# A change to a kernel

A Trainium2 kernel in Tile. Each change is traced through the code before it is run; then its result is given, and at the end why.

## The inputs

From the reference program:

~~~python
D_MODEL = 1024
BATCH = 1
SEQ = 512
DEPTH = 2
DEC_BATCH = 8
DEC_SEQ = 8
PAST_LEN = 4096
PAGE_SIZE = 128
N_AB = (DEPTH + 1) // 2
N_C = DEPTH // 2
RMS_EPS = 1e-6
LN_EPS = 1e-5
RET_HEADS = 4
RET_DK = 128
RET_DV = 128
RET_WIDTH = RET_HEADS * RET_DV
RET_CHUNK = 128
ROPE_BASE = 10000.0
GM_GROUPS = 4
GM_GROUP_DIM = 128
GM_WIDTH = GM_GROUPS * GM_GROUP_DIM
GM_CHUNK = 128
AB_SPLITS = [RET_HEADS * RET_DK, 2 * RET_HEADS * RET_DK, 2 * RET_HEADS * RET_DK + RET_WIDTH,
             2 * RET_HEADS * RET_DK + 2 * RET_WIDTH, 2 * RET_HEADS * RET_DK + 2 * RET_WIDTH + GM_WIDTH]
AB_IN = 2 * RET_HEADS * RET_DK + 2 * RET_WIDTH + 2 * GM_WIDTH
AB_OUT = RET_WIDTH + GM_WIDTH
SWA_HEADS = 16
SWA_KV_HEADS = 2
SWA_HD = 64
SWA_GROUP = SWA_HEADS // SWA_KV_HEADS
WINDOW = 128
SWA_SPLITS = [SWA_HEADS * SWA_HD, (SWA_HEADS + SWA_KV_HEADS) * SWA_HD]
SWA_IN = (SWA_HEADS + 2 * SWA_KV_HEADS) * SWA_HD
SWA_OUT = SWA_HEADS * SWA_HD
D_FF = 4 * D_MODEL
def setup_inputs(seed: int = 0) -> dict:
    key = jax.random.key(seed)
    ks = jax.random.split(key, 24)
    f32 = jnp.float32
    nrm = lambda k, shape, scale: jax.random.normal(k, shape, f32) * scale
    return {
        "x_prompt": nrm(ks[0], (BATCH, SEQ, D_MODEL), 1.0),
        "x_sample": nrm(ks[1], (DEC_BATCH, DEC_SEQ, D_MODEL), 1.0),
        "state_ret": nrm(ks[2], (N_AB, DEC_BATCH, RET_HEADS, RET_DK, RET_DV), 1.0),
        "cache_swa_k": nrm(ks[3], (N_C, DEC_BATCH, WINDOW, SWA_KV_HEADS, SWA_HD), 1.0),
        "cache_swa_v": nrm(ks[4], (N_C, DEC_BATCH, WINDOW, SWA_KV_HEADS, SWA_HD), 1.0),
        "norm_mix": 1.0 + nrm(ks[5], (DEPTH, D_MODEL), 0.05),
        "norm_mlp": 1.0 + nrm(ks[6], (DEPTH, D_MODEL), 0.05),
        "norm_final": 1.0 + nrm(ks[7], (D_MODEL,), 0.05),
        "ab_w_in": nrm(ks[8], (N_AB, D_MODEL, AB_IN), D_MODEL ** -0.5),
        "ab_w_s": nrm(ks[9], (N_AB, GM_GROUPS, GM_CHUNK, GM_CHUNK), GM_CHUNK ** -0.5),
        "ab_b_s": 1.0 + nrm(ks[10], (N_AB, GM_GROUPS, GM_CHUNK), 0.1),
        "ab_ln_g": 1.0 + nrm(ks[11], (N_AB, GM_GROUPS, GM_GROUP_DIM), 0.05),
        "ab_ln_b": nrm(ks[12], (N_AB, GM_GROUPS, GM_GROUP_DIM), 0.05),
        "ab_w_o": nrm(ks[13], (N_AB, AB_OUT, D_MODEL), AB_OUT ** -0.5),
        "swa_w_qkv": nrm(ks[14], (N_C, D_MODEL, SWA_IN), D_MODEL ** -0.5),
        "swa_b_qkv": nrm(ks[15], (N_C, SWA_IN), 0.02),
        "swa_sinks": nrm(ks[16], (N_C, SWA_HEADS), 0.5),
        "swa_w_o": nrm(ks[17], (N_C, SWA_OUT, D_MODEL), SWA_OUT ** -0.5),
        "swa_b_o": nrm(ks[18], (N_C, D_MODEL), 0.02),
        "mlp_w_up": nrm(ks[19], (DEPTH, D_MODEL, D_FF), D_MODEL ** -0.5),
        "mlp_w_down": nrm(ks[20], (DEPTH, D_FF, D_MODEL), D_FF ** -0.5),
    }
def setup_inputs(seed=0):
    import zlib
    import numpy as np
    out = dict(_drawn_inputs(seed))
    spreads = {}
    factors = {'swa_sinks': 8.0, 'swa_b_o': 4.74}
    for name, (base, spread) in spreads.items():
        noise = np.random.default_rng([zlib.crc32(name.encode()), seed]).standard_normal(out[name].shape)
        drawn = base * np.exp(spread * noise) if base else spread * noise
        out[name] = __import__('jax').numpy.asarray(drawn.astype(out[name].dtype))
    for name, factor in factors.items():
        out[name] = (out[name] * factor).astype(out[name].dtype)
    return out
~~~

## The kernel

This version passes the check below. Parts that the changes do not touch are left out, as marked.

~~~python
from contextlib import ExitStack
import numpy as np
import concourse.bacc as bacc
import concourse.bass as bass
import concourse.tile as tile
from concourse import mybir
from concourse.bass_utils import run_bass_kernel_spmd
from concourse._compat import with_exitstack
F32 = mybir.dt.float32
F32R = mybir.dt.float32r
AF = mybir.ActivationFunctionType
ALU = mybir.AluOpType
AX = mybir.AxisListType
PSUM = bass.MemoryType.PSUM
P = 128
D = 1024
KC = D // P
NP = 512
NS = 64
T = NP + NS
TH = T // 2
NB = NP // P
# ... lines 23 to 25 left out
W = 128
FB = 16
# ... lines 28 to 64 left out
    same = (t[None, :] // DL == t[:, None] // DL) & (ds >= 0)
# ... lines 66 to 70 left out
def consts1():
# ... lines 72 to 74 left out
    band = (rel >= 0) & (rel <= W)
# ... lines 76 to 88 left out
COL = {"mix0": 0, "mlp0": 8, "mix1": 16, "mlp1": 24, "fin": 32, "b_o": 40, "b_qkv": 48, "sink_s": 58}
NCOL = 59
@with_exitstack
def hybrid_step(ctx: ExitStack, tc: tile.TileContext, a, o):
    nc = tc.nc
    keep = ctx.enter_context(tc.tile_pool(name="keep", bufs=1))
    wp = ctx.enter_context(tc.tile_pool(name="wp", bufs=3))
    ps = ctx.enter_context(tc.tile_pool(name="ps", bufs=2, space=PSUM))
# ... lines 97 to 101 left out
        return ps.tile([P, 2, 512], F32, name="acc", tag="acc", bufs=2)
    def m_tile(name="m"):
        return ps.tile([P, 512], F32, name=name, tag="m", bufs=4)
# ... lines 105 to 109 left out
    nc.scalar.copy(out=warm, in_=eps_r)
# ... lines 111 to 121 left out
    ident = keep.tile([P, P], F32, name="ident")
# ... lines 123 to 146 left out
    def split_into(src, hi, lo):
        nc.scalar.copy(out=hi, in_=src)
        nc.vector.tensor_tensor(out=lo, in0=src, in1=hi.bitcast(F32), op=ALU.subtract)
    def load_to(n):
        while len(raws) < min(n, len(order)):
            raw = wp.tile([P, 1024], F32, name="raw", tag="raw", bufs=3)
            nc.sync.dma_start(out=raw, in_=order[len(raws)].rearrange("p k c -> p (k c)"))
            raws.append(raw)
    def split_to(n):
        load_to(n)
        while len(parts) < min(n, len(order)):
            hi = wp.tile([P, 1024], F32R, name="whi", tag="whi", bufs=3)
            lo = wp.tile([P, 1024], F32R, name="wlo", tag="wlo", bufs=3)
            split_into(raws[len(parts)], hi, lo)
            parts.append((hi, lo))
# ... lines 162 to 167 left out
    def block(outs, w, x, sides, start, stop):
        for si, (w_, x_) in enumerate(((w[0], x[0]), (w[0], x[1]), (w[1], x[0]))):
            for hf, out in zip(sides, outs):
                nc.tensor.matmul(out, lhsT=w_, rhs=x_[:, half(hf)], start=(start and si == 0), stop=(stop and si == 2))
    def cut(piece, k):
        return [w[:, (k % 8) * P:(k % 8 + 1) * P] for w in piece]
    def gemm(xs, outs=None, sides=(0, 1), mid=None):
        n = len(xs)
        view = None
        if outs is None:
            acc = acc_tile()
# ... lines 179 to 186 stand in the diff
    due = {}
    def later(d, fn):
        due.setdefault(slot[0] + d, []).append(fn)
    def stages():
        for fn in due.pop(slot[0], []):
            fn()
        slot[0] += 1
    def drain():
        while due:
            stages()
    def chunk(xs, evac):
        evac(gemm(xs))
        stages()
    def newton(x, r0, out):
        nc.vector.tensor_tensor(out=x, in0=x, in1=r0, op=ALU.mult)
        nc.vector.tensor_scalar(out=x, in0=x, scalar1=-0.5, scalar2=1.5, op0=ALU.mult, op1=ALU.add)
        nc.vector.tensor_tensor(out=out, in0=x, in1=r0, op=ALU.mult)
    def mean_rsqrt(ones_r, sq, out, temp):
        hi, lo = temp("sqh", F32R), temp("sql", F32R)
        split_into(sq, hi, lo)
        r0, x = temp("rs0"), temp("rsx")
        for hf in range(2):
            ms = m_tile("ms")
            nc.tensor.matmul(ms[:, 0:TH], lhsT=ones_r, rhs=hi[:, half(hf)], start=True, stop=False)
            nc.tensor.matmul(ms[:, 0:TH], lhsT=ones_r, rhs=lo[:, half(hf)], start=False, stop=True)
            nc.scalar.activation(out=r0[:, half(hf)], in_=ms[:, 0:TH], func=AF.Abs_reciprocal_sqrt, bias=eps_r)
            nc.vector.scalar_tensor_tensor(out=x[:, half(hf)], in0=ms[:, 0:TH], scalar=RMS_EPS, in1=r0[:, half(hf)],
                                           op0=ALU.add, op1=ALU.mult)
        newton(x, r0, out)
    class Norm:
        def __init__(self, gcol):
            self.gcol, self.xs, self.ssq = gcol, [], None
        def chunk(self, c):
            self.operands(c)
            self.square(c)
        def operands(self, c):
            g = cols[:, self.gcol + c:self.gcol + c + 1]
            hi = keep.tile([P, T], F32R, name="xhi", tag="xhi", bufs=KC)
            lo = keep.tile([P, T], F32R, name="xlo", tag="xlo", bufs=KC)
# ... lines 226 to 229 left out
        def square(self, c):
            if c == 0:
                self.ssq = ks("ssq")
                nc.scalar.activation(out=self.ssq, in_=h[c], func=AF.Square)
            else:
                sq = ks("sq")
                nc.scalar.activation(out=sq, in_=h[c], func=AF.Square)
                nc.gpsimd.tensor_tensor(out=self.ssq, in0=self.ssq, in1=sq, op=ALU.add)
        def finish(self):
# ... lines 239 to 241 left out
    def add_residual(dc, view, bias=None):
# ... lines 243 to 247 left out
    def mlp(norm, nxt):
        with tc.tile_pool(name="mlp", bufs=2) as mp:
            for fb in range(2):
                acts = []
                def up(view):
# ... lines 253 to 255 left out
                    hi = mp.tile([P, T], F32R, name="ahi", tag="ahi", bufs=FB)
                    lo = mp.tile([P, T], F32R, name="alo", tag="alo", bufs=FB)
# ... lines 258 to 262 left out
                for fc in range(FB):
                    view = gemm(norm.xs)
# ... lines 265 to 274 left out
    def last_block(acts, mp):
        def finish(hf, ssq, last, ys):
# ... lines 277 to 280 left out
            nc.scalar.activation(out=r0, in_=ms[:, 0:TH], func=AF.Abs_reciprocal_sqrt, bias=eps_r)
            nc.vector.scalar_tensor_tensor(out=x, in0=ms[:, 0:TH], scalar=RMS_EPS, in1=r0, op0=ALU.add, op1=ALU.mult)
            newton(x, r0, r)
            for c in range(KC):
                (nc.gpsimd if c % 4 == 3 else nc.vector).tensor_tensor(out=ys[c // 2][:, c % 2, :],
                                                                       in0=ys[c // 2][:, c % 2, :], in1=r, op=ALU.mult)
                if c % 2:
                    (nc.sync if c % 4 == 1 else nc.scalar).dma_start(out=o["y"][hf, :, c - 1:c + 1], in_=ys[c // 2])
        for hf in range(2):
            ys, ssq, sq = [], None, None
            for dc in range(KC):
                out = m_tile("dn")[:, 0:TH]
                gemm(acts, [out], [hf])
                stages()
                hv = h[dc][:, half(hf)]
                nc.vector.tensor_tensor(out=hv, in0=out, in1=hv, op=ALU.add)
                sq = ks("sqf")[:, 0:TH]
# ... lines 298 to 300 left out
                elif dc < KC - 1:
                    nc.gpsimd.tensor_tensor(out=ssq, in0=ssq, in1=sq, op=ALU.add)
                if dc % 2 == 0:
                    ys.append(mp.tile([P, 2, TH], F32, name="y", tag="y", bufs=4))
                nc.scalar.activation(out=ys[-1][:, dc % 2, :], in_=hv, func=AF.Copy,
                                     scale=cols[:, COL["fin"] + dc:COL["fin"] + dc + 1])
            later(0, lambda hf=hf, ssq=ssq, sq=sq, ys=ys: finish(hf, ssq, sq, ys))
        drain()
    def mixer0(norm, nxt):
        with tc.tile_pool(name="mx0", bufs=2) as mp:
            def w(name, dt=F32):
                return mp.tile([P, T], dt, name=name, tag="w", bufs=NW)
            def con(name):
                off, wd = C0W[name]
                return cst[:, off:off + wd]
# ... lines 316 to 321 stand in the diff
                    split_into(first[c // 2], hi, lo)
                for j in range(2):
# ... lines 324 to 333 stand in the diff
            nc.sync.dma_start(out=sinr, in_=a["rot"][1])
            cst = mp.tile([P, C0.shape[1]], F32, name="cst", bufs=1)
            nc.sync.dma_start(out=cst, in_=a["c0"])
            ones_v = mp.tile([P, P], F32R, name="ones_v", bufs=1)
            nc.gpsimd.tensor_scalar(out=ones_v, in0=ones_d, scalar1=float(D // P), scalar2=None, op0=ALU.mult)
            eps_l = mp.tile([P, 1], F32, name="eps_l", bufs=1)
            nc.gpsimd.memset(eps_l, LN_EPS)
            outs = [None] * KC
            def keep_out(k, src):
                hi, lo = w("ohi", F32R), w("olo", F32R)
                split_into(src, hi, lo)
                outs[k] = (hi, lo)
            def rotary(view, out):
                t1, t2 = w("t1"), w("t2")
                nc.vector.tensor_tensor(out=halves(t1), in0=view, in1=halves(cosr), op=ALU.mult)
                nc.vector.tensor_tensor(out=halves(t2[0:64]), in0=view[64:128], in1=halves(sinr[64:128]), op=ALU.mult)
                nc.vector.tensor_tensor(out=halves(t2[64:128]), in0=view[0:64], in1=halves(sinr[0:64]), op=ALU.mult)
                nc.gpsimd.tensor_tensor(out=out, in0=t1, in1=t2, op=ALU.add)
            def to_tokens(src):
                tp, tq = m_tile("tp"), m_tile("tq")
                for n in range(NB):
                    nc.tensor.transpose(out=tp[:, n * P:(n + 1) * P], in_=src[:, n * P:(n + 1) * P], identity=ident)
                nc.tensor.transpose(out=tq[0:NS, 0:P], in_=src[:, NP:T], identity=ident)
                return tp, tq
            vts, kts, kTs, qTs, s0s, ons = {}, {}, {}, {}, {}, {}
            def v_out(hd, view):
                vz = w("vz")
                if isinstance(view, list):
                    for hf in range(2):
                        nc.vector.tensor_tensor(out=vz[:, half(hf)], in0=view[hf][:, 0:TH], in1=norm.rstd[:, half(hf)],
                                                op=ALU.mult)
                else:
                    nc.vector.tensor_tensor(out=halves(vz), in0=view, in1=rv, op=ALU.mult)
                def tokens():
                    tp, tq = to_tokens(vz)
                    vt = w("vt")[:, 0:NP].rearrange("p (n c) -> p n c", n=NB)
                    nc.scalar.copy(out=vt, in_=tp)
                    vs = mp.tile([NS, P], F32, name="vs", tag="vs")
                    nc.scalar.copy(out=vs, in_=tq[0:NS, 0:P])
                    vm = mp.tile([NS, DB, P], F32, name="vm", bufs=1)
                    nc.gpsimd.tensor_tensor(out=vm, in0=vs[:, None, :].broadcast_to([NS, DB, P]),
                                            in1=con("blk")[0:NS, :, None].broadcast_to([NS, DB, P]), op=ALU.mult)
                    vts[hd] = vt, vs, vm
                later(1, tokens)
            def k_out(hd, view):
                kT = kTs[hd] = w("kT")
                rotary(view, kT)
                def tokens():
                    tp, tq = to_tokens(kT)
# ... lines 383 to 385 left out
                    nc.scalar.activation(out=ks_, in_=tq[0:NS, 0:P], func=AF.Copy,
                                         scale=con("kdecs")[0:NS, hd:hd + 1])
                    kts[hd] = kt, ks_
                later(1, tokens)
            def q_out(hd, view):
                s0 = s0s[hd] = mp.tile([P, DB, P], F32, name="s0", tag="s0")
                nc.sync.dma_start(out=s0, in_=a["s0"][hd])
                qT = qTs[hd] = w("qT")
                rotary(view, qT)
                qd = w("qd")
                dec = con("qdec")[:, hd * (P + NS):(hd + 1) * (P + NS)]
                nc.gpsimd.tensor_tensor(out=qd[:, 0:NP].rearrange("p (n i) -> p n i", n=NB),
                                        in0=qT[:, 0:NP].rearrange("p (n i) -> p n i", n=NB),
                                        in1=dec[:, None, 0:P].broadcast_to([P, NB, P]), op=ALU.mult)
                nc.gpsimd.tensor_tensor(out=qd[:, NP:T], in0=qT[:, NP:T], in1=dec[:, P:P + NS], op=ALU.mult)
                later(1, lambda: scores(hd, qd))
            def scores(hd, qd):
# ... lines 403 to 409 left out
                kv = m_tile("kv")
# ... lines 411 to 428 left out
            def mix(hd, qd, sd, sds, st):
# ... lines 430 to 446 left out
                for hf in range(2):
# ... lines 448 to 450 left out
                    nc.vector.scalar_tensor_tensor(out=s0[:, bs, :].rearrange("p b v -> p (b v)"),
                                                   in0=s0[:, bs, :].rearrange("p b v -> p (b v)"),
                                                   scalar=g8, in1=kvs, op0=ALU.mult, op1=ALU.add)
                nc.sync.dma_start(out=o["ret_s"][:, hd].rearrange("b d v -> d b v"), in_=s0)
                osq = w("osq")
                nc.scalar.activation(out=osq, in_=oT, func=AF.Square)
                def normalise():
                    ro = w("ro")
                    mean_rsqrt(ones_v, osq, ro, w)
                    nc.gpsimd.tensor_tensor(out=oT, in0=oT, in1=ro, op=ALU.mult)
                    ons[hd] = oT
                later(1, normalise)
            def gate_out(hd, view):
                gz = w("gz")
                nc.vector.tensor_tensor(out=halves(gz), in0=view, in1=rv, op=ALU.mult)
                nc.scalar.activation(out=gz, in_=gz, func=AF.Silu)
                nc.vector.tensor_tensor(out=gz, in0=gz, in1=ons[hd], op=ALU.mult)
                keep_out(hd, gz)
            oms = {}
            def gv_out(g, view):
                gz = w("gvz")
                nc.vector.tensor_tensor(out=halves(gz), in0=view, in1=rv, op=ALU.mult)
                nc.scalar.activation(out=gz, in_=gz, func=AF.Gelu)
                later(1, lambda: layernorm(g, gz))
            def layernorm(g, gz):
                tp, tq = to_tokens(gz)
                blocks = [(P, tp[:, n * P:(n + 1) * P]) for n in range(NB)] + [(NS, tq[0:NS, 0:P])]
                mv = mp.tile([P, NB + 1, 2], F32, name="mv", tag="mv")
                nc.gpsimd.memset(mv, 1.0)
                for n, (rows_, src) in enumerate(blocks):
                    bst = mp.tile([P, 6], F32, name="bst", tag="bst", bufs=4)
                    nc.vector.bn_stats(out=bst[0:rows_], in_=src)
                    nc.vector.bn_aggr(out=mv[0:rows_, n, :], in_=bst[0:rows_])
                var = mv[:, :, 1]
                r0, x, rl = (mp.tile([P, NB + 1], F32, name=n_, tag=n_) for n_ in ("rl0", "rlx", "rl"))
# ... lines 486 to 492 stand in the diff
                gs = slice(g * P, (g + 1) * P)
                for rows_, ns_ in ((P, slice(0, NB)), (NS, slice(NB, NB + 1))):
                    k = ns_.stop - ns_.start
                    v_ = gvn[0:rows_, ns_, :]
                    nc.gpsimd.tensor_tensor(out=v_, in0=v_, in1=ln_g[0:rows_, None, gs].broadcast_to([rows_, k, P]),
                                            op=ALU.mult)
# ... lines 499 to 505 stand in the diff
                for n in range(NB):
                    nc.tensor.matmul(mx[:, n * P:(n + 1) * P], lhsT=gvn[:, n, :], rhs=wst[:, g, :],
                                     start=True, stop=True)
                nc.tensor.matmul(mxs[:, 0:NS], lhsT=gvn[0:NS, NB, :], rhs=ws8[:, g, :], start=True, stop=True)
                om = oms[g] = w("om")
                nc.vector.tensor_tensor(out=om[:, 0:NP].rearrange("p (n i) -> p n i", n=NB),
                                        in0=mx.rearrange("p (n i) -> p n i", n=NB),
                                        in1=b_s[:, None, gs].broadcast_to([P, NB, P]), op=ALU.add)
                nc.vector.tensor_tensor(out=om[:, NP:T].rearrange("p (b l) -> p b l", b=DB),
                                        in0=mxs[:, 0:NS].rearrange("p (b l) -> p b l", b=DB),
                                        in1=b_s[:, None, g * P:g * P + DL].broadcast_to([P, DB, DL]), op=ALU.add)
            def u_out(g, view):
                gu = w("gu")
                nc.vector.tensor_tensor(out=halves(gu), in0=view, in1=rv, op=ALU.mult)
# ... lines 520 to 527 stand in the diff
            stages()
            chunk(xs, lambda v: q_out(0, v))
            rows = mp.tile([P, 3 * 512], F32, name="rows", bufs=1)
            nc.sync.dma_start(out=rows, in_=a["rows"].partition_broadcast(P))
            ln_g, ln_b, b_s = (rows[:, i * 512:(i + 1) * 512] for i in range(3))
            wst = mp.tile([P, NH, P], F32, name="wst", bufs=1)
            nc.sync.dma_start(out=wst, in_=a["wst"])
            ws8 = mp.tile([NS, NH, NS], F32, name="ws8", bufs=1)
            nc.sync.dma_start(out=ws8, in_=a["ws8"])
            nc.gpsimd.tensor_tensor(out=wst, in0=wst, in1=con("tri")[:, None, :].broadcast_to([P, NH, P]),
                                    op=ALU.mult)
            nc.gpsimd.tensor_tensor(out=ws8, in0=ws8,
                                    in1=con("tris")[0:NS, None, :].broadcast_to([NS, NH, NS]), op=ALU.mult)
            chunk(xs, lambda v: k_out(1, v))
            chunk(xs, lambda v: q_out(1, v))
            for hd in (2, 3):
                chunk(xs, lambda v: v_out(hd, v))
                chunk(xs, lambda v: k_out(hd, v))
                chunk(xs, lambda v: q_out(hd, v))
            for g in range(4):
                chunk(xs, lambda v: gv_out(g, v))
            for hd in range(4):
                chunk(xs, lambda v: gate_out(hd, v))
            for g in range(4):
                chunk(xs, lambda v: u_out(g, v))
            drain()
            for dc in range(KC):
                add_residual(dc, gemm(outs))
                nxt.chunk(dc)
    def mixer1(norm, nxt):
        with tc.tile_pool(name="mx1", bufs=2) as mp:
            def w(name, dt=F32):
                return mp.tile([P, T], dt, name=name, tag="w", bufs=NW1)
            def con(name):
                off, wd = C1W[name]
                return cst[:, off:off + wd]
            cst = mp.tile([P, C1.shape[1]], F32, name="cst1", bufs=1)
            nc.sync.dma_start(out=cst, in_=a["c1"])
            sinks = mp.tile([P, 16], F32, name="sinks", bufs=1)
# ... lines 567 to 572 left out
            xs = norm.xs
# ... lines 574 to 578 left out
            view = gemm(xs)
# ... lines 580 to 582 left out
            kst = [[w(f"k{part}{kv}", F32R)[:, 0:NP] for part in "hl"] for kv in range(2)]
            for kv, kr in enumerate(rows_of):
                for ds_ in rows_of:
                    nc.scalar.copy(out=kst[kv][0][ds_], in_=kT[kr, 0:NP])
                own = kst[kv][0].bitcast(F32)
                for ds_ in rows_of:
                    nc.gpsimd.tensor_tensor(out=kst[kv][1][ds_], in0=kT[kr, 0:NP], in1=own[kr], op=ALU.subtract)
            vt = w("vt")[:, 0:NP].rearrange("p (n c) -> p n c", n=NB)
            kvs = mp.tile([NS, 2, P], F32, name="kvs", bufs=1)
            vs = kvs[:, 0, :]
            def v_out(view):
                vT = scaled(view)
                nc.scalar.activation(out=vT, in_=vT, func=AF.Identity, bias=bq[:, 9:10])
                def tokens():
                    tp, tq = m_tile("tp1"), m_tile("tq1")
                    for n in range(NB):
                        nc.tensor.transpose(out=tp[:, n * P:(n + 1) * P], in_=vT[:, n * P:(n + 1) * P], identity=ident)
                    nc.tensor.transpose(out=tq[0:NS, 0:P], in_=vT[:, NP:T], identity=ident)
                    nc.tensor.transpose(out=tq[0:NS, P:2 * P], in_=kT[:, NP:T], identity=ident)
                    nc.tensor.transpose(out=tq[:, 2 * P:3 * P], in_=kT[:, NP - P:NP], identity=ident)
                    nc.scalar.copy(out=vt, in_=tp)
                    nc.scalar.copy(out=kvs, in_=tq[0:NS, 0:2 * P])
                    klast = mp.tile([P, P], F32, name="klast", bufs=1)
                    nc.vector.tensor_copy(out=klast, in_=tq[:, 2 * P:3 * P])
                    nc.sync.dma_start(out=o["ck_p"], in_=klast)
                    nc.sync.dma_start(out=o["cv_p"], in_=vt[:, NB - 1, :])
                    for b in range(DB):
                        nc.sync.dma_start(out=o["ck_s"][b, W - DL:W, :], in_=kvs[b * DL:(b + 1) * DL, 1, :])
                        nc.sync.dma_start(out=o["cv_s"][b, W - DL:W, :], in_=kvs[b * DL:(b + 1) * DL, 0, :])
                later(1, tokens)
            chunk(xs, v_out)
            qs = mp.tile([P, DB, KC, DL], F32, name="qs", bufs=1)
            outs = [None] * KC
            ss, pts = {}, {}
            def get_out(c):
                if outs[c] is None:
                    if c < LATE:
                        outs[c] = w("ohi", F32R), w("olo", F32R)
# ... lines 621 to 629 stand in the diff
                    nc.scalar.activation(out=s[:, n, cut_:], in_=s[:, n, cut_:], func=AF.Exp, bias=nm[:, n:n + 1],
                                         accum_out=den[:, n:n + 1])
                es = mp.tile([P, cnt], F32, name="es", tag=tag + "e", bufs=3)
                nc.scalar.activation(out=es, in_=nm, func=AF.Exp, bias=sink)
                nc.vector.tensor_tensor(out=den, in0=den, in1=es, op=ALU.add)
                nc.vector.reciprocal(out=den, in_=den)
                lo = 0
                while lo < cnt:
                    hi = lo + 1
# ... lines 639 to 646 stand in the diff
                nc.scalar.activation(out=qs[:, :, c, :], in_=z[:, NP:T].rearrange("p (b l) -> p b l", b=DB),
                                     func=AF.Identity, bias=bq8[:, c:c + 1], scale=SCALE_S)
                qf = z[:, 0:NP]
                nc.scalar.activation(out=qf, in_=qf, func=AF.Identity, bias=bq8[:, c:c + 1], scale=SCALE_S)
                q = [w(f"q{kv}", F32R)[:, 0:NP] for kv in range(2)]
                for kv in range(2):
                    rs, other = rows_of[kv], rows_of[1 - kv]
# ... lines 654 to 698 stand in the diff
                for n in range(NB):
                    for hf in range(0 if n else 1, 2):
                        for kv in range(2):
                            nc.tensor.matmul(op_[rows_of[kv], n * P:(n + 1) * P],
                                             lhsT=vt[:, n - 1 + hf, rows_of[kv]], rhs=pt[kv][:, n, hf, :],
# ... lines 704 to 709 stand in the diff
                spn = m_tile("spn")
                for b in range(DB):
                    for kv in range(2):
                        rs = rows_of[kv]
                        q = qs[rs, b].rearrange("p g l -> p (g l)")
                        nc.tensor.matmul(spc[b // 4][rs, (b % 4) * W:(b % 4 + 1) * W], lhsT=q,
                                         rhs=samp["ck"][b // 4][rs, b % 4, :], start=True, stop=True,
                                         skip_group_check=True)
                        nc.tensor.matmul(spn[rs, b * NS:(b + 1) * NS], lhsT=q, rhs=kT[rs, NP:T],
                                         start=True, stop=True, skip_group_check=True)
                sink = cols[:, COL["sink_s"]:COL["sink_s"] + 1]
# ... lines 721 to 727 stand in the diff
                        out=s[:, :, W:W + NS], in0=spn[:, hf * 256:(hf + 1) * 256].rearrange("p (b t) -> p b t", b=4),
# ... lines 729 to 735 stand in the diff
                for hf in range(2):
                    s = samp["s"][hf]
                    pT = mp.tile([P, 4, 2, P], F32, name="pTS", tag="pT", bufs=3)
                    for j in range(2):
                        tp = m_tile("tpS")
                        for i in range(2):
                            b = 2 * j + i
                            nc.tensor.transpose(out=tp[:, i * 256:i * 256 + P], in_=s[:, b, 0:W], identity=ident)
                            nc.tensor.transpose(out=tp[0:NS, i * 256 + P:(i + 1) * 256], in_=s[:, b, W:W + NS],
                                                identity=ident)
                        tv = tp.rearrange("p (b h i) -> p b h i", b=2, h=2)
                        nc.vector.tensor_copy(out=pT[:, 2 * j:2 * j + 2, 0, :], in_=tv[:, :, 0, :])
                        nc.scalar.copy(out=pT[0:NS, 2 * j:2 * j + 2, 1, :], in_=tv[0:NS, :, 1, :])
                    samp["pT"].append(pT)
            def sample_values():
                op_ = m_tile("opS")
                for b in range(DB):
                    pT, cv = samp["pT"][b // 4], samp["cv"][b // 4]
                    for part in range(2):
                        for rs in rows_of:
                            nc.tensor.matmul(op_[rs, b * 64:(b + 1) * 64],
                                             lhsT=vs[:, rs] if part else cv[:, b % 4, rs],
                                             rhs=pT[0:NS, b % 4, 1, rs] if part else pT[:, b % 4, 0, rs],
                                             start=(part == 0), stop=(part == 1), skip_group_check=True)
                ov = op_.rearrange("p (b g l) -> p g b l", b=DB, g=KC)
                for c in range(KC):
                    hi, lo = get_out(c)
# ... lines 763 to 770 stand in the diff
                        bs = slice(hf * 4, (hf + 1) * 4)
                        for n_, src in (("ck", a["ckT"][:, bs]), ("cv", a["cache_v"][bs].rearrange("b w c -> w b c"))):
# ... lines 773 to 806 stand in the diff
                    view = accs[dc][:, :, 0:TH]
                else:
                    view = gemm(outs)
                add_residual(dc, view, cols[:, COL["b_o"] + dc:COL["b_o"] + dc + 1])
                nxt.chunk(dc)
    n_mix0, n_mlp0, n_mix1, n_mlp1 = (Norm(COL[n]) for n in ("mix0", "mlp0", "mix1", "mlp1"))
    mixer0(n_mix0, n_mlp0)
# ... lines 814 to 816 left out
OUTS = {
    "y": (2, P, KC, TH),
# ... lines 819 to 826 left out
def layouts(i):
    def chunks(w):
        r, c = w.shape
        return w.reshape(r // P, P, c // P, P).transpose(2, 1, 0, 3)
    def down(w):
        return w.reshape(2, 2, 8, P, KC, P).transpose(0, 4, 1, 3, 2, 5)
# ... lines 833 to 841 left out
    sinks = i["swa_sinks"][0]
# ... lines 843 to 889 left out
~~~

## The check

Each version is built for the chip and then run in the instruction-level simulator with its race detector on. The run must end, and the outputs must be finite and agree with the reference within bounds. A version can fail by a data race, a semaphore race, a deadlock, NaN or inf, wrong values, a read of memory that it has not written, or a refusal by the build. The simulator fills memory that was never written with NaN and refuses most reads of bytes that still belong to an earlier tile. Tile gives a tile its slot at its first write; tiles of one tag take their slots in the order in which the code first writes them, while other ready work may be reordered; a deadlock over slots is found when the kernel is built.

## Change 1, to the kernel above

~~~diff
--- before.py
+++ after.py
@@ -179,8 +179,8 @@
             outs, view = [acc[:, hf, 0:TH] for hf in range(2)], acc[:, :, 0:TH]
         got = pieces(n // 8)
         for k in range(n):
-            if mid and mid[0] == k:
-                mid[1]()
+            for fn in (mid or {}).get(k, ()):
+                fn()
             block(outs, cut(got[k // 8], k), xs[k], sides, k == 0, k == n - 1)
         return view
     slot = [0]
@@ -316,6 +316,8 @@
             accs = [acc_tile() for _ in range(2)]
             for c in range(KC):
                 norm.operands(c)
+                if c:
+                    norm.square(c - 1)
                 if c % 2 == 0:
                     hi = wp.tile([P, 512], F32R, name="whf", tag="whi", bufs=3)
                     lo = wp.tile([P, 512], F32R, name="wlf", tag="wlo", bufs=3)
@@ -324,10 +326,10 @@
                     ws = slice((c % 2) * 256 + j * P, (c % 2) * 256 + (j + 1) * P)
                     block([accs[j][:, hf, 0:TH] for hf in range(2)], (hi[:, ws], lo[:, ws]), norm.xs[c], (0, 1),
                           c == 0, c == KC - 1)
-                norm.square(c)
+            norm.square(KC - 1)
             xs = norm.xs
             v1 = [m_tile("v1") for _ in range(2)]
-            gemm(xs, [t[:, 0:TH] for t in v1], mid=(3, norm.finish))
+            gemm(xs, [t[:, 0:TH] for t in v1], mid={3: [norm.finish]})
             rv = norm.rv
             cosr, sinr = w("cosr"), w("sinr")
             nc.sync.dma_start(out=cosr, in_=a["rot"][0])
@@ -486,7 +488,7 @@
                 nc.scalar.activation(out=r0, in_=var, func=AF.Abs_reciprocal_sqrt, bias=eps_l)
                 nc.vector.scalar_tensor_tensor(out=x, in0=var, scalar=LN_EPS, in1=r0, op0=ALU.add, op1=ALU.mult)
                 newton(x, r0, rl)
-                gvn = mp.tile([P, NB + 1, P], F32, name="gvn", tag="gvn")
+                gvn = mp.tile([P, NB + 1, P], F32, name="gvn", tag="gvn", bufs=3)
                 for n, (rows_, src) in enumerate(blocks):
                     nc.vector.tensor_scalar(out=gvn[0:rows_, n, :], in0=src, scalar1=mv[0:rows_, n, 0:1],
                                             scalar2=rl[0:rows_, n:n + 1], op0=ALU.subtract, op1=ALU.mult)
@@ -499,7 +501,7 @@
                     nc.gpsimd.tensor_tensor(out=v_, in0=v_, in1=ln_b[0:rows_, None, gs].broadcast_to([rows_, k, P]),
                                             op=ALU.add)
                 nc.sync.dma_start(out=o["gm"][:, gs], in_=gvn[0:NS, NB, :])
-                later(1, lambda: spatial(g, gvn))
+                later(2, lambda: spatial(g, gvn))
             def spatial(g, gvn):
                 gs = slice(g * P, (g + 1) * P)
                 mx, mxs = m_tile("mx"), m_tile("mxs")
@@ -520,8 +522,8 @@
                 nc.scalar.activation(out=gu, in_=gu, func=AF.Gelu)
                 nc.vector.tensor_tensor(out=gu, in0=gu, in1=oms[g], op=ALU.mult)
                 keep_out(4 + g, gu)
+            v_out(0, accs[0][:, :, 0:TH])
             nc.vector.tensor_tensor(out=cosr, in0=cosr, in1=norm.rstd, op=ALU.mult)
-            v_out(0, accs[0][:, :, 0:TH])
             nc.vector.tensor_tensor(out=sinr, in0=sinr, in1=norm.rstd, op=ALU.mult)
             k_out(0, accs[1][:, :, 0:TH])
             v_out(1, v1)
@@ -621,9 +623,9 @@
                     else:
                         outs[c] = tuple(keep.tile([P, T], F32R, name="o" + t, tag=t, bufs=KC) for t in ("xhi", "xlo"))
                 return outs[c]
-            def softmax(s, m, cuts, sink, tag):
+            def softmax(s, m, cuts, sink, tag, eng):
                 cnt = len(cuts)
-                nm = mp.tile([P, cnt], F32, name="nmax", tag=tag + "n", bufs=3)
+                nm = mp.tile([P, cnt], F32, name="nmax", tag=tag + "n", bufs=4)
                 nc.vector.tensor_scalar(out=nm, in0=m, scalar1=-1.0, scalar2=None, op0=ALU.mult)
                 den = mp.tile([P, cnt], F32, name="den", tag=tag + "d", bufs=3)
                 for n, cut_ in enumerate(cuts):
@@ -639,8 +641,7 @@
                     while hi < cnt and cuts[hi] == cuts[lo]:
                         hi += 1
                     v_ = s[:, lo:hi, cuts[lo]:]
-                    nc.gpsimd.tensor_tensor(out=v_, in0=v_, in1=den[:, lo:hi, None].broadcast_to(list(v_.shape)),
-                                            op=ALU.mult)
+                    eng.tensor_tensor(out=v_, in0=v_, in1=den[:, lo:hi, None].broadcast_to(list(v_.shape)), op=ALU.mult)
                     lo = hi
             def q_out(c, view):
                 z = scaled(view)
@@ -654,45 +655,43 @@
                     nc.scalar.copy(out=q[kv][rs], in_=qf[rs])
                     nc.gpsimd.tensor_tensor(out=q[kv][other], in0=qf[rs], in1=q[kv].bitcast(F32)[rs], op=ALU.subtract)
                 return q
-            def scores(c, q):
-                for kv in range(2):
-                    hd = kv * 8 + c
-                    sink = sinks[:, hd:hd + 1]
-                    s = mp.tile([P, NB, 2 * P], F32, name="s", tag="s", bufs=4)
-                    m = mp.tile([P, NB], F32, name="smax", tag="smm", bufs=3)
-                    for np_ in range(2):
-                        sp = m_tile("sp")
-                        for i in range(2):
-                            n = 2 * np_ + i
-                            lo = max(0, n - 1) * P
-                            wd = P if n == 0 else 2 * P
-                            for part in range(2):
-                                nc.tensor.matmul(sp[:, i * 256 + 256 - wd:(i + 1) * 256],
-                                                 lhsT=q[kv][:, n * P:(n + 1) * P], rhs=kst[kv][part][:, lo:lo + wd],
-                                                 start=(part == 0), stop=(part == 1))
-                        for i in range(2):
-                            n = 2 * np_ + i
-                            c0 = P if n == 0 else 0
-                            nc.vector.tensor_tensor_reduce(out=s[:, n, c0:], in0=sp[:, i * 256 + c0:(i + 1) * 256],
-                                                           in1=con("band")[:, c0:], scale=1.0, scalar=sink,
-                                                           op0=ALU.add, op1=ALU.max, accum_out=m[:, n:n + 1])
-                    softmax(s, m, [P if n == 0 else 0 for n in range(NB)], sink, "sm")
-                    ss[c, kv] = s
-            def transpose_p(c):
-                for kv in range(2):
-                    s = ss.pop((c, kv))
-                    pT = pts[c, kv] = mp.tile([P, NB, 2, P], F32, name="pT", tag="pT", bufs=3)
-                    for np_ in range(2):
-                        tp = m_tile("tpp")
-                        for i in range(1 if np_ == 0 else 0, 4):
-                            n, hf = 2 * np_ + i // 2, i % 2
-                            nc.tensor.transpose(out=tp[:, i * P:(i + 1) * P], in_=s[:, n, hf * P:(hf + 1) * P],
-                                                identity=ident)
-                        dst = pT[:, 2 * np_:2 * np_ + 2].rearrange("p n h i -> p (n h i)")
-                        if np_ == 0:
-                            nc.scalar.copy(out=dst[:, P:512], in_=tp[:, P:512])
-                        else:
-                            nc.vector.tensor_copy(out=dst, in_=tp)
+            def scores(c, q, kv, np_):
+                hd = kv * 8 + c
+                sink = sinks[:, hd:hd + 1]
+                if np_ == 0:
+                    ss[c, kv] = (mp.tile([P, NB, 2 * P], F32, name="s", tag="s", bufs=4),
+                                 mp.tile([P, NB], F32, name="smax", tag="smm", bufs=4))
+                s, m = ss[c, kv]
+                sp = m_tile("sp")
+                for i in range(2):
+                    n = 2 * np_ + i
+                    lo = max(0, n - 1) * P
+                    wd = P if n == 0 else 2 * P
+                    for part in range(2):
+                        nc.tensor.matmul(sp[:, i * 256 + 256 - wd:(i + 1) * 256],
+                                         lhsT=q[kv][:, n * P:(n + 1) * P], rhs=kst[kv][part][:, lo:lo + wd],
+                                         start=(part == 0), stop=(part == 1))
+                for i in range(2):
+                    n = 2 * np_ + i
+                    c0 = P if n == 0 else 0
+                    nc.vector.tensor_tensor_reduce(out=s[:, n, c0:], in0=sp[:, i * 256 + c0:(i + 1) * 256],
+                                                   in1=con("band")[:, c0:], scale=1.0, scalar=sink,
+                                                   op0=ALU.add, op1=ALU.max, accum_out=m[:, n:n + 1])
+                if np_ == 1:
+                    softmax(s, m, [P if n == 0 else 0 for n in range(NB)], sink, "sm", nc.gpsimd)
+            def transpose_p(c, kv, np_):
+                s = ss[c, kv][0]
+                if np_ == 0:
+                    pts[c, kv] = mp.tile([P, NB, 2, P], F32, name="pT", tag="pT", bufs=3)
+                tp = m_tile("tpp")
+                for i in range(1 if np_ == 0 else 0, 4):
+                    n, hf = 2 * np_ + i // 2, i % 2
+                    nc.tensor.transpose(out=tp[:, i * P:(i + 1) * P], in_=s[:, n, hf * P:(hf + 1) * P], identity=ident)
+                dst = pts[c, kv][:, 2 * np_:2 * np_ + 2].rearrange("p n h i -> p (n h i)")
+                if np_ == 0:
+                    nc.scalar.copy(out=dst[:, P:512], in_=tp[:, P:512])
+                else:
+                    nc.vector.tensor_copy(out=dst, in_=tp)
             def values(c):
                 pt = [pts.pop((c, kv)) for kv in range(2)]
                 op_ = m_tile("op1")
@@ -704,6 +703,9 @@
                                              start=(n == 0 or hf == 0), stop=(hf == 1), skip_group_check=True)
                 hi, lo = get_out(c)
                 split_into(op_, hi[:, 0:NP], lo[:, 0:NP])
+            heads = [(kv, np_) for kv in range(2) for np_ in range(2)]
+            def each(fn, *args):
+                return [lambda x=x: fn(*args, *x) for x in heads]
             samp = {}
             def sample_scores():
                 spc = [m_tile("spc") for _ in range(2)]
@@ -721,7 +723,7 @@
                 samp["s"] = []
                 for hf in range(2):
                     s = mp.tile([P, 4, W + NS], F32, name="sS", tag="s", bufs=4)
-                    m = mp.tile([P, 4], F32, name="smaxS", tag="smm", bufs=3)
+                    m = mp.tile([P, 4], F32, name="smaxS", tag="smm", bufs=4)
                     nc.vector.tensor_tensor(out=s[:, :, 0:W], in0=spc[hf].rearrange("p (b w) -> p b w", b=4),
                                             in1=con("cache")[:, None, :].broadcast_to([P, 4, W]), op=ALU.add)
                     nc.vector.tensor_tensor(
@@ -729,7 +731,7 @@
                         in1=con("new")[:, hf * 256:(hf + 1) * 256].rearrange("p (b t) -> p b t", b=4), op=ALU.add)
                     nc.vector.tensor_reduce(out=m, in_=s, axis=AX.X, op=ALU.max)
                     nc.vector.tensor_scalar(out=m, in0=m, scalar1=sink, scalar2=None, op0=ALU.max)
-                    softmax(s, m, [0] * 4, sink, "sm")
+                    softmax(s, m, [0] * 4, sink, "sm", nc.vector)
                     samp["s"].append(s)
             def sample_transpose():
                 samp["pT"] = []
@@ -763,8 +765,23 @@
                     hv, lv = (t[:, NP:T].rearrange("p (b l) -> p b l", b=DB) for t in (hi, lo))
                     nc.scalar.copy(out=hv, in_=ov[:, c])
                     nc.vector.tensor_tensor(out=lv, in0=ov[:, c], in1=hv.bitcast(F32), op=ALU.subtract)
+            q = {}
             for c in range(KC):
-                q = q_out(c, gemm(xs))
+                mid = {k: [] for k in range(KC)}
+                if c >= 3:
+                    for k, fn in enumerate(each(transpose_p, c - 3)):
+                        mid[k].append(fn)
+                    mid[5].append(lambda c=c: values(c - 3))
+                if c >= 1:
+                    fns = each(scores, c - 1, q[c - 1])
+                    for k, fn in zip((5, 6, 7), fns):
+                        mid[k].append(fn)
+                if c == 0:
+                    mid[2] = due.pop(slot[0], [])
+                view = gemm(xs, mid=mid)
+                if c >= 1:
+                    fns[3]()
+                q[c] = q_out(c, view)
                 if c == 6:
                     samp["ck"], samp["cv"] = [], []
                     for hf in range(2):
@@ -773,34 +790,33 @@
                             t = w(n_)[:, 0:512].rearrange("p (b w) -> p b w", b=4)
                             nc.sync.dma_start(out=t, in_=src)
                             samp[n_].append(t)
-                later(1, lambda c=c, q=q: scores(c, q))
-                later(2, lambda c=c: transpose_p(c))
-                later(3, lambda c=c: values(c))
-                due.get(slot[0], []).reverse()
-                stages()
-            due.clear()
             accs = [acc_tile() for _ in range(2)]
             got = [pieces(1)[0] for _ in range(2)]
             def part(j, hf, ks_):
                 for k in ks_:
                     block([accs[j][:, hf, 0:TH]], cut(got[j], k), outs[k], [hf], k == 0, k == KC - 1)
-            part(0, 0, range(0, 5))
-            scores(7, q)
+            def run(fns):
+                for fn in fns:
+                    fn()
+            run(each(transpose_p, 5))
+            part(0, 0, range(0, 3))
+            sample_scores()
             values(5)
+            part(0, 0, range(3, 5))
+            run(each(scores, 7, q[7]))
             part(1, 0, range(0, 5))
-            transpose_p(6)
-            sample_scores()
+            run(each(transpose_p, 6))
             part(0, 0, [5])
+            part(1, 0, [5])
             values(6)
-            part(1, 0, [5])
-            transpose_p(7)
+            sample_transpose()
             part(0, 0, [6])
             part(1, 0, [6])
+            sample_values()
+            run(each(transpose_p, 7))
             values(7)
-            sample_transpose()
             part(0, 0, [7])
             part(1, 0, [7])
-            sample_values()
             for dc in range(KC):
                 if dc < 2:
                     part(dc, 1, range(KC))
~~~

### Trace

1. Hunks in the diff's order.
- `gemm`: `mid` becomes a dict from k to a list of functions.
- mixer0 opening: `norm.square(c - 1)` is called one trip later, with `norm.square(KC - 1)` after the loop; `mid={3: [norm.finish]}`.
- `gvn` gets 3 buffers; `spatial` is deferred by 2 stages.
- `v_out(0, ...)` moves ahead of the `cosr` scaling.
- `softmax` takes `eng`; `nmax` goes to 4 buffers.
- `scores` and `transpose_p` are split by `kv, np_`; `smax` goes to 4 buffers. The tag `s` stays at 4 and `pT` at 3.
- `heads` and `each` are new.
- `sample_scores`: `smm` goes to 4, and the multiply goes to `nc.vector`.
- The mixer1 loop feeds scores and transposes through `mid`; the tail is reordered.

2. `gemm`. `for fn in (mid or {}).get(k, ())` accepts None and a dict. Both callers that pass `mid` now pass dicts of lists. Mixer0 still runs `norm.finish` before block 3. Closed.

3. Squares. Does any sum lose a chunk? Trips c=1..7 call square(0)..square(6), then square(7) follows. `ssq` is created at square(0), and `finish` comes later, inside the gemm. All eight are added, each from its own `h[c]`.

4. `gvn` and `spatial`. For gv_out(g) in slot s, layernorm runs in s+1 and spatial in s+3. In slot s+3 the due list holds spatial(g), appended at s+1, before layernorm(g+2), appended at s+2. At most two tiles are held when a new one is written, and three slots exist. For g=3, spatial lands two gates before the last gate, so `oms[3]` is set before any `u_out`. The `w` ring size `NW` is left out, so its margin cannot be counted.

5. `v_out(0)` reads `accs[0]` and `rv`, not `cosr`. `rv` is assigned after the gemm. Nothing is lost by the swap.

6. `softmax` with `nc.vector`: `v_` and `den` are both fp32 tiles in SBUF, both starting at partition 0, so the two-input start-quadrant warning of the Trainium skill's VectorE page does not apply. The operands are legal.

7. Names in the mixer1 loop. At c=0, `due.pop(slot[0], [])` takes v_out's `tokens`: `later(1, ...)` keyed slot+1, and `chunk`'s `stages()` raised the slot to that number. So `vt`, `vs` and the `kvs` rows are written at k=2 of the first gemm, ahead of every value product. `each(...)` binds x by default, and `args` holds `q[c-1]`. `fns[3]()` runs after the gemm. Each c therefore gets four scores calls in the order (0,0), (0,1), (1,0), (1,1).

8. Slots of tag `s` in the loop. Does the fourth buffer suffice? In trip c, transposes of c-3 run at k=0..3 and scores(c-1) writes at k=5, 6, 7 and afterwards. Trip 3: live before is s of 0 and 1 (4 tiles); the transposes of 0 free two; scores(2) takes two. Middle trip 5: live 2 and 3, free 2, write 4. Trip 7: live 4 and 5, free 4, write 6. After the loop the live tiles are 5k0, 5k1, 6k0, 6k1: all four. The transposes freeing a slot precede the write needing it on every trip.

9. `pT` (3 slots): transposes of c-3 take two at k=0 and k=2, and values(c-3) at k=5 frees them. The next pair follows in the next trip. In the tail, pT of 5 is freed by values(5) before transposes of 6, those by values(6) before `sample_transpose`, and those by `sample_values` before transposes of 7. No shortage.

10. Tail, tag `s`, by the code:
- `run(each(transpose_p, 5))`: the last reads of 5k0, 5k1. Held: 6k0, 6k1.
- `sample_scores()`: `s = mp.tile([P, 4, W + NS], F32, name="sS", tag="s", bufs=4)` twice. S0, S1 take the free slots. Held: 6k0, 6k1, S0, S1, all four.
- `run(each(scores, 7, q[7]))`: needs slots for 7k0 and 7k1 at their first write, the `tensor_tensor_reduce(out=s[:, n, c0:], ...)`.
- `run(each(transpose_p, 6))`: only here are 6k0 and 6k1 read for the last time.
- `sample_transpose()`: later still, last reads of S0, S1.
So 7k0 must wait for a release made by code placed after it.

11. Can the scheduler step around this by running the transposes of 6 early? They are ready work on TensorE as far as their input goes, so the question is their output. `tp = m_tile("tpp")` uses tag `m`, `bufs=4`, and tiles of one tag are first written in code order. Ahead of tpp(6) in that order are the four `sp = m_tile("sp")` of scores(7), one for each (kv, np_). The `m` tiles earlier still (tpp of 5, spc ×2, spn, op1) have readers that need neither 7k0 nor 7k1; they can drain.
 The four sp tiles then fill all four `m` slots. Their only readers are the reductions:
- sp(0,0) and sp(0,1) are read into 7k0.
- sp(1,0) and sp(1,1) are read into 7k1.
 Neither destination has a slot, so no sp is released.

12. Closing the ring: tpp(6,0,0) waits for an sp slot; sp(0,0) waits for its reduction; the reduction waits for an `s` slot; the first two candidates, 6k0 and 6k1, wait for transposes of 6 that write tpp. The other two, S0 and S1, are read by the `tpS` tiles, also `m` tiles and later than tpp(6). The blocks `part(1, 0, range(0, 5))` use `acc` and free nothing. No choice of free slot or order breaks it.

13. Was this ring absent before? There the tail ran scores(7), then transpose_p(6), then `sample_scores`. With 5 already transposed in the last stage, scores(7) took its two slots, and the samples took those of 6. The live set reached 4, not 6. The reorder moved `sample_scores` ahead, and the `s` pool was not enlarged.

14. Remaining places. Tag `smm` with 4: the readers of `m` are in softmax, through `nm`, so it frees by itself. `w` slots for q and the caches depend on `NW1`, which is left out. Values: `part(0, 0, range(0, 3))` reads outs[0..2], written by values(0..2); `part(0, 0, range(3, 5))` reads 3 and 4, also done in the loop. Halves with hf=0 cover columns 0..287, below NP, so sample columns are not needed before hf=1.

15. Weighing: the slot ring in steps 10 to 12 is certain on every schedule, and it is found while the kernel is built, before any value or race could be seen. Nothing in the earlier hunks shows a fault or a build refusal of another kind. The forecast is a deadlock over slots between tag `s` and PSUM tag `m` in mixer1's tail.

Verdict before the run: it deadlocks (chance of passing: 3 in 100).

### Result

The version deadlocked.

~~~text
DeadlockException: Deadlock detected!
Tile raw_8528 (needed by I-8529, InstDMACopy from kernel.py::153) is waiting for a slot of tag 'raw' (without tag= or offset=, a tile's tag is its name) of pool 'wp' (bufs=3); all of that tag's slots are held by raw_8004, raw_8010, raw_8465.
Tile whi_8461 (needed by I-8463, InstTensorCopy from kernel.py::148) is waiting for a slot of tag 'whi' (without tag= or offset=, a tile's tag is its name) of pool 'wp' (bufs=3); all of that tag's slots are held by whi_7833, whi_8000, whi_8006.
Tile s_8141 (needed by I-8148, InstCustomDveAnt from kernel.py::677) is waiting for a slot of tag 's' (without tag= or offset=, a tile's tag is its name) of pool 'mx1' (bufs=4); all of that tag's slots are held by sS_8080, sS_8098, s_7912, s_7953.
Tile tpp_8215 (needed by I-8216, InstMatmult from kernel.py::689) is waiting for a slot of tag 'm' of pool 'ps' (bufs=4); all of that tag's slots are held by sp_8143, sp_8150, sp_8172, sp_8179.
Tile acc_8460 (needed by I-8467, InstMatmult from kernel.py::171) is waiting for a slot of tag 'acc' (without tag= or offset=, a tile's tag is its name) of pool 'ps' (bufs=2); all of that tag's slots are held by acc_7998, acc_7999.
If the tiles on a line above must be live at the same time, raise bufs= for their tag or give some of them another tag.
  line 891, in kernel: with tile.TileContext(nc) as tc:
~~~

## Trying a fix

Steps 10 to 12 found this ring. s_8141 is head 7's first tile; sS_8080, sS_8098, s_7912 and s_7953 are the samples' and head 6's. tpp_8215, head 6's first transpose output, waits behind the four sp tiles. The raw, whi and acc lines belong to work queued behind it.

~~~diff
--- before.py
+++ after.py
@@ -804,7 +804,7 @@
             values(5)
             part(0, 0, range(3, 5))
+            run(each(transpose_p, 6))
             run(each(scores, 7, q[7]))
             part(1, 0, range(0, 5))
-            run(each(transpose_p, 6))
             part(0, 0, [5])
             part(1, 0, [5])
~~~

Head 6's tpp tiles now precede head 7's sp tiles in tag m, so both s slots of head 6 come free for head 7. Live s tiles stay at four. values(5) already frees its pT pair before head 6 takes two of three slots; values(6) frees those before sample_transpose. No buffer is added. The remaining risk is a later fault hidden by the deadlock, perhaps in left-out w or keep counts; the printed order suggests none. Chance of passing: 88 in 100.

The patched version passed the check.

The pass confirms that the wait over slots is gone and that nothing it hid fails the check; the patched version was not run on a chip. The patch cures the fault, and every other line of the change stays, though no run tested any hunk alone. It gives up having `scores(7)` and `part(1, 0, ...)` ahead of the transposes of chunk 6. "head 7's first tile" and "head 6's" are false: 7 and 6 are chunks `c`, and `hd = kv * 8 + c` gives each chunk two heads.

## Why change 1 failed

The stated rule that tiles of one tag are first written in code order decides the case: a `tpp` tile cannot pass the `sp` tiles placed before it, although its own input is ready. The older tail was protected because `sample_scores()` came after `transpose_p(6)`, so the samples took slots of `s` that chunk 6 had given back, and `scores(7)` found those of chunk 5 free.

On a chip. The build stops while the instructions are being ordered, so no program exists and nothing reaches a chip.

The trace in hindsight. The forecast was right, and steps 10 to 12 decided it.

Step 4 is false in "lands two gates before the last gate": `gv_out(3)` in slot s puts `spatial` in s+3, the slot of gate 2, one before the last. `oms[3]` is still ready before `u_out`.

Step 14 is false in "the readers of `m` are in softmax": `sample_scores` also reads it in `nc.vector.tensor_scalar(out=m, in0=m, ...)`.

The `w` rings in steps 4 and 14 rested on left-out `NW` and `NW1`. The patched version keeps those uses, so its pass settles them for slots.

To carry over. When a change reorders code that writes or last reads tiles, list the live tiles of each tag at every first write in the reordered stretch. Where no slot is free, check that the instruction releasing one does not itself wait, directly or through a tile of any tag, for the work that needs the slot.
